# A change to a kernel

A Trainium2 kernel in Tile. Each change is traced through the code before it is run; then its result is given, and at the end why.

## The inputs

From the reference program:

~~~python
D_MODEL = 1024
BATCH = 1
SEQ = 512
DEPTH = 1
GRID_W = 64
NA_HEADS = 16
NA_HEAD_DIM = 64
ATTN_W = NA_HEADS * NA_HEAD_DIM
WIN_R = 8
WIN_C = 16
SSD_EXPAND = 2
D_INNER = SSD_EXPAND * D_MODEL
SSD_HEAD_DIM = 64
SSD_HEADS = D_INNER // SSD_HEAD_DIM
SSD_GROUPS = 8
HEADS_PER_GROUP = SSD_HEADS // SSD_GROUPS
D_STATE = 128
CONV_K = 5
CHUNK = 128
CONV_CH = D_INNER + 2 * SSD_GROUPS * D_STATE
NORM_GROUP = D_INNER // SSD_GROUPS
D_FF = 4 * D_MODEL
N_BRANCH = 2
N_IN = 3 * ATTN_W + D_INNER + CONV_CH + 2 * SSD_HEADS + N_BRANCH * D_MODEL
DN_ALPHA = (2 * DEPTH) ** 0.25
DN_BETA = (8 * DEPTH) ** -0.25
LN_EPS = 1e-5
RMS_EPS = 1e-5
kernel_name = "hybrid_natten_ssd_deepnorm_encoder"
~~~

The reference program's inputs, by name, type and shape:

~~~text
x: float32 [1, 512, 1024]
ln0_g: float32 [1024]
ln0_b: float32 [1024]
w_in: float32 [1, 1024, 11328]
conv_w: float32 [1, 5, 4096]
conv_b: float32 [1, 4096]
a_log: float32 [1, 2, 32]
dt_bias: float32 [1, 2, 32]
d_skip: float32 [1, 32]
ssd_norm_w: float32 [1, 2048]
rpb: float32 [1, 16, 15, 31]
w_attn_br: float32 [1, 1024, 1024]
w_ssd_br: float32 [1, 2048, 1024]
b_gate: float32 [1, 2048]
w_o: float32 [1, 1024, 1024]
ln1_g: float32 [1, 1024]
ln1_b: float32 [1, 1024]
w_ff1: float32 [1, 1024, 4096]
w_ff2: float32 [1, 4096, 1024]
ln2_g: float32 [1, 1024]
ln2_b: float32 [1, 1024]
~~~

## The kernel

This version passes the check below. Parts that the changes do not touch are left out, as marked.

~~~python
import heapq
import random
from contextlib import ExitStack
import numpy as np
import concourse.bass as bass
import concourse.tile as tile
from concourse import mybir
from concourse._compat import with_exitstack
F32 = mybir.dt.float32
F32R = mybir.dt.float32r
I32 = mybir.dt.int32
AF = mybir.ActivationFunctionType
# ... lines 13 to 16 left out
S = 512
D = 1024
NT = S // P
# ... lines 20 to 34 left out
BANKS = {"mm": 2, "tr": 2, "cb": 1, "yd": 1, "so": 2}
# ... lines 36 to 52 left out
LN0_BANKS = (("tr", "tr", "yd", "so"), ("tr", "tr", "yd", "tr"))
# ... lines 54 to 90 left out
class Plan:
# ... lines 92 to 94 left out
        self.tags, self.ops, self.tiles = tags, [], {}
# ... lines 96 to 113 left out
    def order(self, nudges=()):
# ... lines 115 to 134 left out
            o["tiles"] = sorted({k[0] for k in o["r"] + o["w"] if k[0] in self.tiles})
            for t in o["tiles"]:
# ... lines 137 to 139 left out
        first = {t: u[0] for t, u in users.items()}
        fixed = {}
        for t, u in users.items():
            tag = self.tiles[t].tag
            if tag in ("mm", "ws", "wh", "wl"):
                fixed.setdefault(tag, []).append(t)
        for tag, ts in fixed.items():
            ts.sort(key=lambda t: first[t])
            for a, b in zip(ts, ts[self.tags[tag]:]):
                pred[first[b]].update(users[a])
# ... lines 150 to 173 left out
        held = set()
# ... lines 175 to 184 left out
        waiting = [i for i in range(n) if not deg[i]]
# ... lines 186 to 192 left out
        while done < n:
# ... lines 194 to 203 left out
                for x in ops[i]["tiles"]:
# ... lines 205 to 218 left out
                    for x in o["tiles"]:
# ... lines 220 to 231 left out
                for x in o["tiles"]:
# ... lines 233 to 253 left out
            assert events or done >= n, "the plan is stuck"
# ... lines 255 to 260 left out
        at = {i: p for p, i in enumerate(order)}
        pred = [set(p) for p in self.pred]
        slots = {g: [None] * c for g, c in self.tags.items()}
        for i in order:
            for x in ops[i]["tiles"]:
# ... lines 266 to 280 left out
        for _ in range(n):
# ... lines 282 to 321 left out
def encoder_layer(ctx, tc, x, w_in, w_attn_br, w_ssd_br, w_o, w_ff1, w_ff2, pcols, rows64,
# ... lines 323 to 325 left out
        if dbg is not None and name in dbg:
            nc.sync.dma_start(dbg[name], ap)
    cp = ctx.enter_context(tc.tile_pool(name="cp", bufs=1))
    wp = ctx.enter_context(tc.tile_pool(name="wp", bufs=2))
    dp = ctx.enter_context(tc.tile_pool(name="dp", bufs=1, space=DRAM))
    psx = ctx.enter_context(tc.tile_pool(name="psx", bufs=1, space=PSUM))
    def split_weights(parts, nk, ncol, name, hi, lo, eng=nc.vector, pool=None, after=None):
        st = (pool or wp).tile([P, nk, ncol], F32, tag="ws", name=f"ws_{name}")
# ... lines 334 to 351 left out
            hi, lo = [pool.tile([P, nk, ncol], F32R, tag=n, name=f"{n}_{name}") for n in ("wh", "wl")]
# ... lines 353 to 386 left out
    ge = tc.tile_pool(name="ge", bufs=1, side="right", reuse_waits="tile")
# ... lines 388 to 400 left out
    def to_channels(xn, t0, nt, gcol, bcol, dsth, dstl, keep, name):
        for k in range(KD):
            tp = psx.tile([P, nt, P], F32, tag="tr", bufs=BANKS["tr"], name=f"tp_{name}_{k}")
# ... lines 404 to 412 left out
    def project(ps, w, col, width=P):
        wh, wl = w
        for k in range(KD):
            ins = mm3(ps, wh[:, k, col : col + width], wl[:, k, col : col + width], hTh[:, k, :],
                      hTl[:, k, :], k == 0, k == KD - 1)
        return ins
    def by_dir(t, c, g):
        return t[:, c, :].rearrange("p (d h) -> p d h", d=2)[:, :, g * HPG : (g + 1) * HPG]
    plan = Plan({"mm": BANKS["mm"], "tr": BANKS["tr"], "cb": BANKS["cb"], "yd": BANKS["yd"],
                 "so": BANKS["so"], "ws": 2, "wh": 2, "wl": 2, "cv": 6, "sz": 1, "btok": 1, "xtok": 1,
# ... lines 423 to 425 left out
    def bank(name, tag, shape):
        return plan.tile(name, tag, psx, shape, F32)
    def local(name, tag, shape, dtype=F32):
        return plan.tile(name, tag, sbp, shape, dtype)
    def slab(name, parts, nk, ncol, engs, shift=0):
        ws = plan.tile(f"ws_{name}", "ws", wp, [P, nk, ncol], F32)
        wh, wl = [plan.tile(f"{n}_{name}", n, wp, [P, 2112], F32R, lambda t: wide(t, nk, shift))
                  for n in ("wh", "wl")]
        c = 0
        keys = []
        for j, (src, r0, c0, n) in enumerate(parts):
            op("SP", 4.0 * n / ncol, lambda src=src, r0=r0, c0=c0, n=n, c=c: nc.sync.dma_start(
                ws()[:, :, c : c + n],
                src[r0 : r0 + nk * P, c0 : c0 + n].rearrange("(k p) c -> p k c", p=P)),
               r=[("behind", 0)], w=[(ws.name, j)], at=4.8 if name == "x0" else 4.4)
# ... lines 441 to 452 left out
    def load(key, us, dst, source, at=0.0):
        op("SP", us, lambda: nc.sync.dma_start(dst() if callable(dst) else dst, source),
           r=() if key[0] in (xts[0].name, xts[1].name) else [("behind", 0)], w=[key], at=at)
    xts = [plan.tile(f"xt{t}", "bc", sbp, [P, D], F32) for t in range(NT)]
    xns = [plan.tile(f"xn{t}", "gt", gep, [P, D], F32) for t in range(NT)]
# ... lines 458 to 462 left out
    op("POOL", 0.2, lambda: nc.gpsimd.tensor_copy(xts[2]()[:1, :1], xts[0]()[:1, :1]),
       r=[(xts[0].name, 0)], w=[(xts[2].name, 0), ("behind", 0)])
# ... lines 465 to 521 left out
    dtps = bank("ps_dt", "cb", [P, S])
# ... lines 523 to 525 left out
    for half in range(2):
        sl = slice(half * 256, (half + 1) * 256)
        tps = [bank(f"tp_h0_{half}_{i}", b, [P, 2, 2, P]) for i, b in enumerate(LN0_BANKS[half])]
# ... lines 529 to 565 left out
    op("SP", 1.1, load_cst, r=[("behind", 0)], w=[("cst", 0)], at=5.0)
# ... lines 567 to 581 left out
    tpd = bank("tp_dt", "tr", [P, NT, 64])
# ... lines 583 to 642 left out
    pcs = bank("pcs", "cb", [P, 2, NT, 64])
# ... lines 644 to 648 left out
    for d, (tri, tag) in enumerate(((tri_f, "yd"), (tri_b, "yd"))):
        pt = bank(f"ps_acsT{d}", tag, [P, S])
# ... lines 651 to 670 left out
        wh, wl = w
# ... lines 672 to 679 left out
    def conv(g, i, ps, ct):
        acc = local(f"cv{g}_{i}", "cv", [P, S])
        def tap(j):
            return pc[:, PC_CW + ct * 5 + j : PC_CW + ct * 5 + j + 1]
        op("ACT", 0.78, lambda: nc.scalar.activation(acc(), ps(), AF.Identity,
                                                     bias=pc[:, PC_CB + ct : PC_CB + ct + 1],
                                                     scale=tap(2)), r=[(ps.name, 0), (ps.name, 1)],
           w=[(acc.name, 0)])
        for j in (0, 1, 3, 4):
# ... lines 689 to 691 left out
            op("DVE", 0.75, lambda j=j, o=o, n=n: nc.vector.scalar_tensor_tensor(
                out=acc()[:, o], in0=ps()[:, n], scalar=tap(j), in1=acc()[:, o], op0=ALU.mult,
                op1=ALU.add), r=[(ps.name, 0), (ps.name, 1), (acc.name, 0)], w=[(acc.name, 0)])
        op("ACT", 0.64, lambda: nc.scalar.activation(acc(), acc(), AF.Silu), r=[(acc.name, 0)],
           w=[(acc.name, 0)], table="silu")
        return acc
    def ssd_project(g, wb, wx):
        parts = ((wb, 0, 16 + g), (wb, P, 24 + g), (wx, 0, 2 * g), (wx, P, 2 * g + 1))
        if g:
            out = []
            for i, (w, col, ct) in enumerate(parts):
                ps = bank(f"ps_x{g}_{i}", "mm", [P, S])
# ... lines 704 to 706 left out
        pss = [bank(f"ps_x0_{i}", tag, [P, S]) for i, tag in enumerate(("mm", "mm", "so", "so"))]
# ... lines 708 to 719 left out
    def z_project(g):
        wh, wl = slab(f"z{g}", [(w_in, 0, OFF_Z + g * 256, 256)], KD, 256, (nc.gpsimd, nc.gpsimd), 16)
        sz = local(f"sz{g}", "sz", [P, NT, 256])
        for c2 in range(2):
            ps = bank(f"ps_z{g}_{c2}", "mm", [P, 2, 256])
# ... lines 725 to 746 left out
    def ssd(g, bT, cT, x0, x1):
        xT = (x0, x1)
        hs = slice(g * HPG, (g + 1) * HPG)
        tpb = bank(f"tp_b{g}", "tr", [P, NT, P])
# ... lines 751 to 757 left out
        cb = bank(f"cb{g}", "cb", [P, NT, P])
        def f_cb():
            for c in range(NT):
                sl = slice(c * P, (c + 1) * P)
                nc.tensor.matmul(cb()[:, c, :], bT()[:, sl], cT()[:, sl], start=True, stop=True)
        op("PE", 0.9, f_cb, r=[(bT.name, 0), (cT.name, 0), ("amd", 0)], w=[(cb.name, 0)])
        xtok = local(f"xtok{g}", "xtok", [P, NT, 256])
        for c2 in range(2):
            tpx = bank(f"tp_x{g}_{c2}", "tr", [P, 2, 256])
# ... lines 767 to 778 left out
        for c in range(NT):
            op("DVE", 0.37, lambda c=c: nc.vector.tensor_tensor_reduce(
                out=junk(), in0=cb()[:, c, :], in1=ident, scale=1.0, scalar=0.0, op0=ALU.mult,
                op1=ALU.add, accum_out=cbd()[:, c : c + 1]), r=[(cb.name, 0)],
# ... lines 783 to 810 left out
        st = bank(f"st{g}_03", "so", [P, 2, 256])
# ... lines 812 to 819 left out
        for step, (src, dst, si, di) in enumerate((((2, 3), (4, -1), (2, 5), (4, 3)),
                                                   ((4, -1), (6, -5), (4, 3), (6, 1)))):
            st_ = bank(f"st{g}_{step}", "so", [P, 2, 256])
# ... lines 823 to 835 left out
        for c2 in range(2):
            cs = slice(2 * c2, 2 * c2 + 2)
            yd = bank(f"yd{g}_{c2}", "yd", [P, 2, 256])
            for c in (2 * c2, 2 * c2 + 1):
# ... lines 840 to 852 left out
                op("DVE", 0.69, lambda c=c, bc=bc: nc.vector.tensor_tensor(
                    out=bc()[:, 1], in0=bc()[:, 1], in1=cb()[:, c : c + 1, :].to_broadcast([P, HPG, P]),
                    op=ALU.mult), r=[(bc.name, 1), (cb.name, 0)], w=[(bc.name, 1)])
# ... lines 856 to 865 left out
            for c in (2 * c2, 2 * c2 + 1):
                ds = [d for d in range(2) if (c, d) not in ((0, 0), (3, 1))]
                yo = bank(f"yo{g}_{c}", "so", [P, 2, 256])
# ... lines 869 to 892 left out
    def gated_norm(g, yz, sz):
# ... lines 894 to 919 left out
        for _ in range(3):
# ... lines 921 to 938 left out
        for i in range(2):
            tpy = bank(f"tp_y{g}_{i}", "tr", [P, NT, P])
# ... lines 941 to 952 left out
    def ssd_branch(g, yh, yl):
        wh, wl = slab(f"sbr{g}", [(w_ssd_br, g * 256, 0, D)], 2, D, SBR_ENG)
        for d in range(KD):
            ps = bank(f"ps_sbr{g}_{d}", "mm", [P, S])
# ... lines 957 to 969 left out
    def behind(ins, other, why):
        tc.add_manual_dep(ins.ins, other.ins.name, mybir.DependencyInfo(
            mybir.DependencyClass.Sync, mybir.DependencyReason.DATA), reason=why)
    def merge_gates(d2, br, tags=None, after=None):
        wg = weights([(w_in, 0, OFF_G + br * D + d2 * 256, 256)], KD, 256, f"g{d2}_{br}")
        gt = gep.tile([P, 2, S], F32, tag="gt", bufs=4, name=f"gt{d2}_{br}")
        sig = []
        for j in range(2):
            d = 2 * d2 + j
            tag = tags[j] if tags else "mm"
# ... lines 980 to 983 left out
        if tags:
            for x in sig if after else sig[:1]:
                behind(x, after or done, "one change of the table")
        return gt
    def gate_ops(d2, br):
        wg = slab(f"g{d2}_{br}", [(w_in, 0, OFF_G + br * D + d2 * 256, 256)], KD, 256,
                  (nc.vector, nc.vector))
        gt = plan.tile(f"gt{d2}_{br}", "gt", gep, [P, 2, S], F32)
        for j in range(2):
            d = 2 * d2 + j
            ps = bank(f"ps_g{d}_{br}", "mm", [P, S])
# ... lines 995 to 1040 left out
    for s in range(2):
        pss = [psx.tile([P, 512], F32, tag=tag, bufs=BANKS[tag], name=f"ps_v{s}_{b}")
               for b, tag in enumerate(("so", "tr", "so", "tr"))]
# ... lines 1044 to 1057 left out
    at = tc.tile_pool(name="at", bufs=1, reuse_waits="tile")
# ... lines 1059 to 1069 left out
    for pr in range(NH // 2):
        wqk = weights([(w_in, 0, OFF_Q + pr * P, P), (w_in, 0, OFF_K + pr * P, P)], KD, 256, f"qk{pr}")
        psq = psx.tile([P, S], F32, tag="mm", bufs=BANKS["mm"], name=f"ps_q{pr}")
# ... lines 1073 to 1083 left out
        psk = psx.tile([P, S], F32, tag="mm", bufs=BANKS["mm"], name=f"ps_k{pr}")
# ... lines 1085 to 1093 left out
        for hh in range(2):
# ... lines 1095 to 1116 left out
            for m2 in range(2):
                pss = psx.tile([P, 2, 256], F32, tag="so", bufs=BANKS["so"], name=f"pss{h}_{m2}")
# ... lines 1119 to 1139 left out
            for b2 in range(2):
                tp = psx.tile([P, 2, 2, P], F32, tag="tr", bufs=BANKS["tr"], name=f"tp_p{h}_{b2}")
# ... lines 1142 to 1172 left out
        elif pr > 3:
            for k in (2 * (pr - 4), 2 * (pr - 4) + 1):
                ins = high(k)
    gates.append([merge_gates(1, 0, ("cb", "mm")), merge_gates(1, 1, ("mm", "cb"), last)])
# ... lines 1177 to 1180 left out
    for k in range(KD):
        low = nc.vector.tensor_tensor(out=aTl[k], in0=aT[:, k], in1=aTh[:, k].bitcast(F32),
                                      op=ALU.subtract)
        if 2 <= k < 6:
            behind(low, spread, "the last head's weights")
    ya = app.tile([P, KD, S], F32, tag="aT", name="ya")
    for d2 in range(4):
        wa = weights([(w_attn_br, 0, d2 * 256, 256)], KD, 256, f"abr{d2}",
                     nc.vector if d2 else nc.gpsimd,
                     after=(high_t.ins, high_t.ins) if d2 == 1 else None)
        tag = ("so", "mm")[d2 % 2]
        pss = [psx.tile([P, S], F32, tag=tag, bufs=BANKS[tag], name=f"ps_abr{2 * d2 + j}")
               for j in range(2)]
        def steps(j, ks, parts):
            ins = []
            for k in ks:
                w = [t[:, k, j * P : (j + 1) * P] for t in wa]
                for p, (u, v) in enumerate(((w[0], aTh[:, k, :]), (w[1], aTh[:, k, :]), (w[0], aTl[k]))):
                    if p in parts:
                        ins.append(nc.tensor.matmul(pss[j], u, v, start=k + p == 0,
                                                    stop=k == KD - 1 and p == 2))
            return ins
# ... lines 1203 to 1205 left out
        else:
            for j in range(2):
                steps(j, range(6), (0, 1))
            for j in range(2):
                behind(steps(j, range(6), (2,))[0], last, "the last head")
# ... lines 1211 to 1232 left out
    for d2 in range(4):
# ... lines 1234 to 1236 left out
        for j in range(2):
# ... lines 1238 to 1240 left out
            if d2 == 0:
                behind(gy, vdone, "the values")
# ... lines 1243 to 1254 left out
        r = gep.tile([P, D], F32, tag="gt", bufs=4, name=f"row{i}")
        nc.sync.dma_start(r, ln_rows[i].partition_broadcast(P))
        return r
    row1 = [row(2), row(3)]
# ... lines 1259 to 1261 left out
    fp = ctx.enter_context(tc.tile_pool(name="fp", bufs=1, reuse_waits="tile"))
    h1Th = fp.tile([P, KD, S], F32R, tag="h1Th", name="h1Th")
    h1Tl = fp.tile([P, KD, S], F32R, tag="h1Tl", name="h1Tl")
    acc = [fp.tile([P, D], F32, name=f"acc{t}") for t in range(NT)]
    h0.update({t: first_norm(t, acc[t], nc.gpsimd) for t in (2, 3)})
    w3p = ctx.enter_context(tc.tile_pool(name="w3", bufs=1, reuse_waits="tile"))
# ... lines 1268 to 1280 left out
        return [pool.tile(shape, F32R, tag=n, name=f"{n}_{name}") for n in ("wh3", "wl3")]
# ... lines 1282 to 1292 left out
    for t2 in range(2):
        toks = (2 * t2, 2 * t2 + 1)
        for c in range(2):
            cs = slice(c * 512, (c + 1) * 512)
            tag = ("mm", "so")[c]
# ... lines 1298 to 1305 left out
        if t2:
            early = []
            for s in range(2):
                w1 = weights([(w_ff1, 0, s * 256, 256)], KD, 256, f"f1_0_{s}", shift=16)
                for j in range(2):
                    tag = ("so", "yd", "cb", "so")[2 * s + j]
# ... lines 1312 to 1314 left out
        for t in toks:
            layer_norm_core(epp, h0[t], acc[t], f"1_{t}")
        if not t2:
            h1a = [gep.tile([P, 4, 256], F32, tag="gt", bufs=4, name=f"h1a{i}") for i in range(2)]
        keep = [h1b[:, k] if t2 else h1a[k // 4][:, k % 4] for k in range(KD)]
        to_channels([acc[t] for t in toks], toks[0], 2, PC_G1, PC_B1, h1Th, h1Tl, keep, f"h1_{t2}")
# ... lines 1321 to 1340 left out
    fap = ctx.enter_context(tc.tile_pool(name="fa", bufs=1, reuse_waits="tile"))
    NQ = D_FF // D
    gep.tile([P, 56], F32, name="ge_pad")
    pairs = [[gep.tile([P, 4, 256], F32R, tag="gt", bufs=4, name=f"sq{n}_{i}") for n in "hl"]
             for i in range(2)]
# ... lines 1346 to 1357 left out
    banks = [("so", "so"), ("yd", "cb"), ("tr", "tr")]
# ... lines 1359 to 1363 left out
    def ff2_strassen(h, q0, r2):
        np_ = len(r2)
        begun, made, fetched, first = set(), [0], [0], []
# ... lines 1367 to 1370 left out
        def block(name, i, n, c):
            t = raw(f"{h}_{name}_{c}")
            load = nc.gpsimd.dma_start(t, rows(i, n, c))
            if fetched[0] < 3 and h == 0:
                tc.add_manual_dep(load.ins, begin.ins.name, mybir.DependencyInfo(
                    mybir.DependencyClass.Sync, mybir.DependencyReason.DATA),
                    reason="behind the first quarter's squares")
# ... lines 1378 to 1383 left out
        def split(hi, lo, src):
            for x, k in zip(src, halves):
# ... lines 1386 to 1388 left out
                if first:
                    behind(low, first[-1], "the difference of squares first")
            first.clear()
            return hi, lo
        def left(name, c, x, y=None):
            def part(m, i, k):
                o = i * np_ + c
                return r2[o // 2][:, o % 2 * 4 : o % 2 * 4 + 4][:, k, m * 256 : (m + 1) * 256]
# ... lines 1397 to 1399 left out
                for i, k in enumerate(halves):
                    diff = nc.vector.tensor_tensor(out=t[:, k], in0=src[i], in1=part(*y, k),
                                                   op=ALU.subtract)
                src = [t[:, k] for k in halves]
            pair = pairs[made[0] % len(pairs)]
            made[0] += 1
            both = split(*pair, src)
            if y is not None:
                first.append(diff)
            return both
        def right(name, c, x):
            return split(*parts(f"f2_{h}_{name}_{c}", [P, 4, 512]), x)
        def product(n, ls, rs, *sums):
            pss = [psx.tile([P, 512], F32, tag=t, bufs=BANKS[t], name=f"ps_f2_{h}_{n}_{j}")
                   for j, t in enumerate(banks[made[0] // np_ % 3])]
            for c in range(np_):
                l, r = ls(c), rs(c)
                for k in range(4):
                    for j in range(2):
                        mm3(pss[j], l[0][:, k, j * P : (j + 1) * P], l[1][:, k, j * P : (j + 1) * P],
                            r[0][:, k], r[1][:, k], c + k == 0, c == np_ - 1 and k == 3)
                if c == np_ - 1:
                    for x in sums:
                        into(pss, *x)
                yield
        def into(pss, m, n, op=ALU.add):
            cs = slice(n * 512, (n + 1) * 512)
            for j, ps in enumerate(pss):
                o = acc[2 * m + j][:, cs]
                if q0 == 0 and (m, n) not in begun:
                    nc.vector.scalar_tensor_tensor(out=o, in0=o, scalar=ALPHA, in1=ps, op0=ALU.mult,
                                                   op1=op)
                else:
                    nc.vector.tensor_tensor(out=o, in0=o, in1=ps, op=op)
            begun.add((m, n))
        def total(name, x, y):
            return lambda c: right(name, c, plus(block(name, *x, c), *y, c))
        sub = ALU.subtract
        yield from product(3, lambda c: left("3", c, (0, 0)), total("3", (0, 1), (1, 1)),
                           (0, 1), (1, 1))
        yield from product(6, lambda c: left("6", c, (1, 0), (0, 0)), total("6", (0, 0), (0, 1)),
                           (1, 1))
        yield from product(2, lambda c: left("2", c, (1, 0), (1, 1)),
                           lambda c: right("2", c, block("2", 0, 0, c)), (1, 0), (1, 1, sub))
        yield from product(4, lambda c: left("4", c, (1, 1)), total("4", (1, 0), (0, 0)),
                           (1, 0), (0, 0))
        b11 = []
        def right1(c):
            if not c:
                b11.extend(block("5", 1, 1, i) for i in range(np_))
            t = raw(f"{h}_1_{c}")
            x = [t[:, k] for k in halves]
            for i in range(2):
                nc.scalar.activation(x[i], b11[c][i], AF.Copy, scale=-1.0)
            return right("1", c, plus(x, 0, 0, c))
        yield from product(1, lambda c: left("1", c, (0, 0), (1, 1)), right1, (1, 1), (0, 0))
        yield from product(5, lambda c: left("5", c, (0, 0), (0, 1)),
                           lambda c: right("5", c, b11[c]), (0, 0), (0, 1, sub))
        yield from product(7, lambda c: left("7", c, (0, 1), (1, 1)), total("7", (1, 0), (1, 1)),
                           (0, 0))
    def pair_weights(fq, s):
        ws = wp.tile([P, KD, 256], F32, tag="ws", name=f"ws_f1_{fq}_{s}")
        nc.sync.dma_start(ws, w_ff1[:, fq * D + s * 256 : fq * D + (s + 1) * 256].rearrange(
            "(k p) c -> p k c", p=P))
        (ah, al), (bh, bl) = [[t.rearrange("p k c -> p (k c)").rearrange(
            "p (b k c) -> p b k c", b=4, k=4) for t in parts(f"f1{x}_{fq}_{s}", [P, KD, 256])]
            for x in "ab"]
        w4 = ws.rearrange("p (h k) (n c) -> p h n k c", h=2, n=2)
        b11, b12, b21, b22 = w4[:, 0, 0], w4[:, 0, 1], w4[:, 1, 0], w4[:, 1, 1]
        def both(hi, lo, src):
            nc.scalar.activation(hi, src, AF.Copy)
            nc.vector.tensor_tensor(out=lo, in0=src, in1=hi.bitcast(F32), op=ALU.subtract)
        def diff(eng, out, x, y):
            eng.tensor_tensor(out=out, in0=x, in1=y, op=ALU.subtract)
        both(ah[:, 0:2], al[:, 0:2], w4[:, :, 0])
        both(ah[:, 2], al[:, 2], b22)
        diff(nc.vector, b11, b12, b11)
        diff(nc.gpsimd, b12, b22, b12)
        diff(nc.vector, b22, b22, b11)
        diff(nc.gpsimd, b21, b21, b22)
        both(bh[:, 0:2], bl[:, 0:2], w4[:, 0])
        both(bh[:, 2:4], bl[:, 2:4], w4[:, 1])
        return (ah, al), (bh, bl)
    def ff1_pair(fq, s, a, b):
        def bank(name, tag):
            return psx.tile([P, 2, 256], F32, tag=tag, bufs=BANKS[tag], name=f"ps_f1{name}_{fq}_{s}")
        def plain(i, j):
            return [t[:, 4 * j : 4 * j + 4, i * 256 : (i + 1) * 256] for t in (h1Th, h1Tl)]
        def product(o, w, b, x):
            for k in range(4):
                mm3(o, w[0][:, b, k], w[1][:, b, k], x[0][:, k], x[1][:, k], not k, k == 3)
        sums4 = list(zip(sh, sl))
        u = gep.tile([P, 4, 256], F32, tag="gt", bufs=4, name=f"u_{fq}_{s}")
        out = r2[fq][:, 2 * s : 2 * s + 2].rearrange("p f t -> p (f t)").rearrange("p (q t) -> p q t", q=4)
        p1, p26, p43, p75 = bank("1", "mm"), bank("26", "mm"), bank("43", "so"), bank("75", "tr")
        m1 = fap.tile([P, S], F32, tag="rl", bufs=2, name=f"m1_{fq}_{s}")[:, :256]
        m75, x75 = u[:, 0:2], u[:, 2:4]
        product(p1[:, 0], a, 0, plain(0, 0))
        nc.scalar.activation(m1, p1[:, 0], AF.Copy)
        product(p26[:, 0], a, 1, plain(0, 1))
        product(p43[:, 1], a, 2, sums4[3])
        product(p75[:, 1], b, 0, sums4[0])
        product(p75[:, 0], b, 1, sums4[2])
        ins = nc.scalar.activation(m75, p75, AF.Copy)
        product(p26[:, 1], b, 3, sums4[1])
        nc.vector.tensor_tensor(out=out[:, 0:4:3], in0=p26, in1=m1.unsqueeze(1).to_broadcast([P, 2, 256]),
                                op=ALU.add)
        nc.gpsimd.tensor_tensor(out=x75, in0=m75, in1=out[:, 3:4].to_broadcast([P, 2, 256]), op=ALU.add)
        nc.gpsimd.tensor_tensor(out=out[:, 3], in0=x75[:, 1], in1=m75[:, 0], op=ALU.add)
        product(p43[:, 0], b, 2, plain(1, 1))
        nc.vector.tensor_tensor(out=out[:, 1:3], in0=p43, in1=x75, op=ALU.add)
        flat = out.rearrange("p q t -> p (q t)")
        nc.scalar.activation(flat, flat, AF.Relu)
        nc.scalar.activation(flat, flat, AF.Square)
        return ins
    def ff1_tile(fq, f, last):
        s, j = f // 2, f % 2
        if fq == 0 and s < 2:
            w1, ps = early[f]
            ff1_half(w1, j, ps, 1)
        else:
            if j == 0:
                slab[0] = split_weights([(w_ff1, 0, fq * D + s * 256, 256)], KD, 256, f"f1_{fq}_{s}",
                                        *parts(f"f1_{fq}_{s}", [P, KD, 256]))
            w1 = slab[0]
            ps = psx.tile([P, S], F32, tag="mm", bufs=BANKS["mm"], name=f"ps_f1_{fq}_{f}")
            for k in range(KD):
                mm3(ps, w1[0][:, k, j * P : (j + 1) * P], w1[1][:, k, j * P : (j + 1) * P],
                    h1Th[:, k, :], h1Tl[:, k, :], k == 0, k == KD - 1)
        rl = fap.tile([P, S], F32, tag="rl", bufs=2, name=f"rl{fq}_{f}")
        nc.scalar.activation(rl, ps, AF.Relu)
        if last:
            nc.vector.tensor_tensor(out=rl, in0=rl, in1=ps, op=ALU.mult)
            nc.scalar.activation(gh[:, f, :], rl, AF.Copy)
            return nc.vector.tensor_tensor(out=gl[:, f, :], in0=rl, in1=gh[:, f, :].bitcast(F32),
                                           op=ALU.subtract)
        return nc.scalar.activation(r2[fq][:, f, :], rl, AF.Square)
    slab = [None]
    def squares(name, dtype=F32):
        return fap.tile([P, KD, S], dtype, tag="r2", bufs=2, name=name)
    def third_squares(name, shape=[P, KD, S], dtype=F32):
        return ffp.tile(shape, dtype, tag="r2c", bufs=1, name=name)
# ... lines 1542 to 1570 stand in the diff
    for _ in run:
        pass
    gh, gl = squares("gh", F32R), squares("gl", F32R)
    run = ff2_strassen(1, 2, r2[2:])
    for f in range(0, KD, 2):
        ff1_tile(3, f, True)
        ff1_tile(3, f + 1, True)
        for _ in range(2):
            next(run, None)
    r0 = (NQ - 1) * D
    rest = third_squares("w2_4", [P, 2, 4, 512], F32R)
    slabs = [[split_weights([(w_ff2, r0 + k0 * P, i * 512, 512)], 4, 512, f"f2_3_{i}_{k0}", *x)
              for k0, x in y] for i, y in enumerate((
                  ((0, [fap.tile([P, 4, 512], F32R, tag="wr", bufs=2, name=f"w2{n}_0") for n in "hl"]),
                   (4, [rest[:, n] for n in range(2)])),
                  ((0, parts("f2_3_1_0", [P, 4, 512])), (4, parts("f2_3_1_4", [P, 4, 512])))))]
    row2 = [row(4), row(5)]
    for t in range(NT):
        ends = (0, 512, 768, D) if t == NT - 1 else (0, 512, D)
        st = ffp.tile([P, len(ends) - 1, 6], F32, tag=f"ln2_st{len(ends)}", bufs=2, name=f"ln2_st{t}")
        for i, (c0, c1) in enumerate(zip(ends, ends[1:])):
            ps = psx.tile([P, c1 - c0], F32, tag="mm", bufs=BANKS["mm"], name=f"ps_f2_3_{t}_{i}")
            cs = slice(c0 % 512, c0 % 512 + c1 - c0)
            for k0, w2 in zip((0, 4), slabs[c0 // 512]):
                ff2(ps, t, w2[0][:, :, cs], w2[1][:, :, cs], k0)
            nc.vector.tensor_tensor(out=acc[t][:, c0:c1], in0=ps, in1=acc[t][:, c0:c1], op=ALU.add)
            nc.vector.bn_stats(st[:, i, :], acc[t][:, c0:c1])
        mv = ffp.tile([P, 2], F32, tag="ln2_mv", bufs=2, name=f"ln2_mv{t}")
        nc.vector.bn_aggr(mv, st)
        r = root(ffp, mv[:, 1:2], f"2_{t}")
        for c in range(2):
            cs = slice(c * 512, (c + 1) * 512)
            nc.vector.scalar_tensor_tensor(out=acc[t][:, cs], in0=acc[t][:, cs], scalar=mv[:, 0:1],
                                           in1=row2[0][:, cs], op0=ALU.subtract, op1=ALU.mult)
        for i, (c0, c1) in enumerate(zip(ends, ends[1:])):
            nc.vector.scalar_tensor_tensor(out=acc[t][:, c0:c1], in0=acc[t][:, c0:c1], scalar=r,
                                           in1=row2[1][:, c0:c1], op0=ALU.mult, op1=ALU.add)
            (nc.scalar if i == 1 else nc.sync).dma_start(out[t * P : (t + 1) * P, c0:c1], acc[t][:, c0:c1])
    ge.__exit__(None, None, None)
def constants():
    i = np.arange(P)
    c = np.zeros((P, CC_N), np.float32)
    c[:, CC_ID : CC_ID + P] = np.eye(P)
    c[:, CC_TF : CC_TF + P] = i[:, None] <= i[None, :]
    c[:, CC_TB : CC_TB + P] = i[:, None] >= i[None, :]
    qi = 15 - i % 16
    for half in range(2):
        j = half * 16 + i % 16
        d = j[None, :] - qi[:, None]
        ok = (d >= 0) & (d <= 15)
        c[:, CC_MI + half * P : CC_MI + (half + 1) * P] = np.where(ok, 0.0, -1e30)
        ok = np.broadcast_to((qi[:, None] >= 8) == (half == 0), (P, P))
        c[:, CC_M0 + half * P : CC_M0 + (half + 1) * P] = np.where(ok, 0.0, -1e30)
    lm = np.broadcast_to((i[None, :] < i[:, None])[:, None, :], (P, HPG, P)).astype(np.int32)
    return c, np.ascontiguousarray(lm)
def lay_out(inp):
    def cols(v, n):
        return v.reshape(n, P).T
    a = {k: np.asarray(v) for k, v in inp.items()}
    cw = a["conv_w"][0].reshape(5, CT, P).transpose(2, 1, 0).reshape(P, CT * 5)
    pcols = np.concatenate(
        [cw, cols(a["conv_b"][0], CT), cols(a["b_gate"][0], 16), cols(a["ssd_norm_w"][0], 16),
         cols(a["ln0_g"], KD), cols(a["ln0_b"], KD), cols(a["ln1_g"][0], KD),
         cols(a["ln1_b"][0], KD)], axis=1)
    c, lm = constants()
    arrays = {
        "x": a["x"][0], "w_in": a["w_in"][0], "w_attn_br": a["w_attn_br"][0],
        "w_ssd_br": a["w_ssd_br"][0], "w_o": a["w_o"][0], "w_ff1": a["w_ff1"][0],
        "w_ff2": a["w_ff2"][0], "pcols": pcols,
        "rows64": np.concatenate([a["dt_bias"].reshape(1, 64), a["a_log"].reshape(1, 64)]),
        "d_skip": a["d_skip"][0],
        "ln_rows": np.stack([a["ln0_g"], a["ln0_b"], a["ln1_g"][0], a["ln1_b"][0], a["ln2_g"][0],
                             a["ln2_b"][0]]),
        "rpb_pad": np.pad(a["rpb"][0], ((0, 0), (0, 0), (8, RPB_W - 39))),
        "consts": c, "lmask": lm,
    }
    return {k: np.ascontiguousarray(v) for k, v in arrays.items()}
def kernel(**inputs):
    import concourse.bacc as bacc
    from concourse.bass_utils import run_bass_kernel_spmd
# ... lines 1651 to 1660 left out
~~~

## The check

Each version is built for the chip and then run in the instruction-level simulator with its race detector on. The run must end, and the outputs must be finite and agree with the reference within bounds. A version can fail by a data race, a semaphore race, a deadlock, NaN or inf, wrong values, a read of memory that it has not written, or a refusal by the build. The simulator fills memory that was never written with NaN and refuses most reads of bytes that still belong to an earlier tile. Tile gives a tile its slot at its first write; tiles of one tag take their slots in the order in which the code first writes them, while other ready work may be reordered; a deadlock over slots is found when the kernel is built. The race detector takes semaphore waits and drains, with what follows from them, as order. Queue order serves between TensorE's matmuls and transposes, except in the row-tile case below; on another engine it does not order a compute instruction's write after an earlier compute instruction's read, whatever the distance. It also counts as data races, when nothing orders them, two engines on one PSUM bank and 32-partition quadrant, reads included; two matmuls from different row tiles of one tiling mode into one bank and quadrant; and two Pool instructions in which different Q7 cores both read or both write the same 16 partitions, the cores being counted from each operand's start partition. A wait on an engine's compute instruction covers its earlier compute instructions. Most reads of SBUF or PSUM bytes last written under another tensor's name are refused, padding included.

## Change 1, to the kernel above

~~~diff
--- before.py
+++ after.py
@@ -1542,29 +1542,31 @@
     r2 = [squares(f"r2_{fq}") for fq in (1, 0)][::-1]
     fap.tile([P, S], F32, tag="rl", bufs=2, name="rl_place")
     fap.tile([P, 4, 512], F32, tag="wr", bufs=2, name="wr_place")
-    def affine(t, i):
-        return nc.vector.tensor_tensor(out=acc[t], in0=acc[t], in1=row1[i], op=(ALU.mult, ALU.add)[i])
+    def affine(t, i, first):
+        aff = nc.vector.tensor_tensor(out=acc[t], in0=acc[t], in1=row1[i], op=(ALU.mult, ALU.add)[i])
+        tc.add_manual_dep(aff.ins, first.ins.name, mybir.DependencyInfo(
+            mybir.DependencyClass.Sync, mybir.DependencyReason.DATA), reason="behind the first channels")
     for f in range(6):
-        ins = ff1_tile(0, f, False)
-        if f == 4:
-            fifth = ins
+        ff1_tile(0, f, False)
     order = [(0, 3), (1, 0), (1, 1), (1, 2), (1, 3)]
     ready = pair_weights(*order[0])
+    run = ff2_strassen(0, 0, r2)
     for n, (fq, s) in enumerate(order):
         w = ready
         if n + 1 < len(order):
             ready = pair_weights(*order[n + 1])
+        else:
+            next(run)
         ins = ff1_pair(fq, s, *w)
         if n == 1:
             begin = ins
-        for t, i in ((n - 1, 0), (n - 1, 1)) if n else ():
-            aff = affine(t, i)
+        for i in range(2) if n < 4 else ():
+            affine(n, i, ins)
     sp.__exit__(None, None, None)
     ffp = ctx.enter_context(tc.tile_pool(name="ffp", bufs=1, reuse_waits="tile"))
     r2.append(third_squares("r2_2"))
-    run = ff2_strassen(0, 0, r2[:2])
     for f in range(0, KD, 2):
-        for _ in range(3):
+        for _ in range(3 if f else 2):
             next(run)
         ff1_tile(2, f, False)
         ff1_tile(2, f + 1, False)
~~~

### Trace

1. The hunk in the diff's order.
 - `affine(t, i, first)` now adds a Sync dependency from each affine instruction to `first`; it touches `acc[t]`, `row1[i]` and semaphores that Tile makes.
 - `fifth` goes; `ff1_tile(0, f, False)` for f = 0..5 stays.
 - `run = ff2_strassen(0, 0, r2)` moves up before the pair loop, with the list itself in place of `r2[:2]`.
 - In the last trip (n = 4), `next(run)` takes the place of the missing look-ahead, before `ff1_pair(1, 3)`. It touches the `pairs` tiles (tag "gt"), two PSUM tiles of product 3, raw blocks and split weights.
 - The affines run for n = 0..3 on `acc[n]`, behind the `ins` of the same trip, where before they ran for n = 1..4 on `acc[n - 1]`.
 - The first trip of the f loop pulls two steps in place of three.

2. Affines. Trips n = 0, 1, 2, 3 give `affine(n, 0, ins)` and `affine(n, 1, ins)`, so `acc[0]` to `acc[3]` each get the multiplication, then the addition, as before. `first` is `ins = nc.scalar.activation(m75, p75, AF.Copy)` of the same trip, and nothing in the printed `ff1_pair` reads `acc` or `row1`, so the new edge points backward only. All eight are written before `next(run)` at n = 4, so `into` reads finished rows. This closes on `for i in range(2) if n < 4 else ()`.

3. Does the list argument alter `np_`? `ff2_strassen` is a generator, so `np_ = len(r2)` runs at the first `next`, which is at n = 4, before `r2.append(third_squares("r2_2"))`. The length is then 2, so `np_` = 2. Inside `part`, `o = i * np_ + c` reaches at most 3, so `r2[o // 2]` reaches index 1; the later third entry is never indexed. The name `begin`, read in `block`, is bound at n = 1. Both close.

4. Step counts. Seven products with two yields each make 14 steps. Before, f = 0, 2, 4, 6 pulled 3 each, or 12, and the tail `for _ in run` drained the rest. Now the pulls are 1 + 2 + 3 + 3 + 3 = 12. The count agrees.

5. What does the first step read? Product 3 with c = 0 uses `left("3", 0, (0, 0))`: o = 0, so `r2[0][:, 0:4]`. Those channels come from `ff1_tile(0, 0..3)`, all written earlier. With c = 1, o = 1, so `r2[0][:, 4:8]`, from `ff1_tile(0, 4..5)` and `ff1_pair(0, 3)`, whose `out` is `r2[0][:, 6:8]`. Neither step needs `r2[1]`, which `ff1_pair(1, 3)` is still to finish. No unwritten read here.

6. PSUM slots. In `product`, `pss` comes from `banks[made[0] // np_ % 3]` with `made[0]` = 0: `("so", "so")`. BANKS gives "so" 2 slots, so `ps_f2_0_3_0` and `ps_f2_0_3_1` take both. Their first writes are the `mm3` calls of c = 0, and the yield comes with the group open: `stop` is at `c == np_ - 1 and k == 3`, and `into` reads them only at c = 1. So both slots are held until the second step's matmuls and the DVE additions of `into` are done.

7. Next in code order is `ff1_pair(1, 3)`. It has `bank("43", "so")`, first written by `product(p43[:, 1], a, 2, sums4[3])`. Tiles of one tag are first written in code order, so p43 comes third after the two product tiles and needs one of their slots. Its other tiles are "mm", "mm" and "tr", not in question. So p43 waits for step c = 1 of product 3, whose instructions stand later in the code. Can those go ahead? Other ready work may be reordered, and step 5 shows that their squares are ready, so this alone does not settle it; the operands of c = 1 have to be followed.

8. The operands of c = 1. `left("3", 1, ...)` takes `pairs[made[0] % len(pairs)]` with `made[0]` = 1, so `pairs[1]`: tiles `sqh_1` and `sql_1`, tag "gt", `bufs=4`. Their first write is in this `split`, since c = 0 wrote only `pairs[0]`. The body of `split` is partly left out, but it returns `hi, lo`, the operands of `mm3`, so both must be written before the matmuls.

9. Slots of "gt" around n = 4, in order of first write:
 - `u_0_3`, `u_1_0`, `u_1_1`, `u_1_2`, each released when its pair ends;
 - `sqh_0`, `sql_0`, first written in the new `next(run)`;
 - `u_1_3`, first written by `ins = nc.scalar.activation(m75, p75, AF.Copy)`;
 - `sqh_1`, `sql_1`, first written in the second step.
 The rows of `row1` share the tag and are free once the last affine has run. `sqh_0` and `sql_0` are reused by name at made = 2, 4, ... through the whole generator, so their slots are held far beyond this point. That is 2 slots, and `u_1_3` makes 3. `sqh_1` and `sql_1` would make 5 against 4. One of the last two must wait for the release of `u_1_3`.

10. When is `u_1_3` released? Its last reader is `nc.vector.tensor_tensor(out=out[:, 1:3], in0=p43, in1=x75, op=ALU.add)`, with `x75 = u[:, 2:4]`. That reads p43, so it cannot run before p43 is written.

11. The circle: p43 needs a "so" slot; that needs the end of product 3's group; that needs the matmuls of c = 1; those need both `sqh_1` and `sql_1`; one of those needs the slot of `u_1_3`; that needs the addition that reads p43. Does another order open it? If `pairs[1]` took its slots before `u_1_3`, the four pair tiles would fill the tag to the end of the generator, `u_1_3` would get none, and the last squares of `r2[1]`, which later products read through `part` (product 6's (1, 0)), would never be made. So no order of ready work opens it.

12. Was the circle there before? `run` was first pulled after the pair loop, so every `u` stood before all `pairs` tiles and p43 stood before `ps_f2_0_3_*`; with nothing of the generator between, both tags were released forward. The look-ahead `pair_weights(*order[n + 1])` is unaltered.

13. Remaining places. `sp.__exit__` and `ffp` come after the first step; the first step's tiles are from `gep` and the PSUM pool or pools whose choice (`raw`, `parts`) is in left-out lines, so nothing is claimed there. No new operand form is introduced: the affines stay on VectorE with two SBUF inputs.

14. Weighing: numbers, counts and coverage of `r2` hold. The slot circle between "so" (2) and "gt" (4) rests on printed bounds and does not depend on the schedule, and it arises when slots are given, before anything runs. The forecast is a deadlock over slots, found when the kernel is built.

Verdict before the run: it deadlocks (chance of passing: 4 in 100).

### Result

The version deadlocked.

~~~text
DeadlockException: Deadlock detected!
Tile ps_f143_1_3_8929 (needed by I-8957, InstMatmult from kernel.py::358) is waiting for a slot of tag 'so' of pool 'psx' (bufs=2); all of that tag's slots are held by ps_f2_0_3_0_8886, ps_f2_0_3_1_8887.
Tile w2r_0_2_0_9230 (needed by I-9231, InstDMACopy from kernel.py::1373) is waiting for a slot of tag 'ws' of pool 'wp' (bufs=2); all of that tag's slots are held by w2r_0_3_1_9033, ws_f1_2_0_9116.
Tile wh3_f2_0_3_1_9037 (needed by I-9039, InstActivation from kernel.py::1386) is waiting for a slot of tag 'wh3' of pool 'w3' (bufs=1); all of that tag's slots are held by wh3_f1a_1_3_8770.
Tile sql_1_8219 (needed by I-9030, InstTensorTensor from kernel.py::1387) is waiting for a slot of tag 'gt' of pool 'ge' (bufs=4); all of that tag's slots are held by sqh_0_8216, sqh_1_8218, sql_0_8217, u_1_3_8926.
Tile w2r_0_2_1_9269 (needed by I-9270, InstDMACopy from kernel.py::1373) is waiting for a slot of tag 'wr' of pool 'fa' (bufs=2); all of that tag's slots are held by w2r_0_6_0_9080, w2r_0_6_1_9185.
Tile wh_f1_2_0_9114 (needed by I-9118, InstActivation from kernel.py::344) is waiting for a slot of tag 'wh' of pool 'wp' (bufs=2); all of that tag's slots are held by wh_f1b_1_3_8772, wh_f2_0_6_0_9084.
If the tiles on a line above must be live at the same time, raise bufs= for their tag or give some of them another tag.
  line 1659, in kernel: with tile.TileContext(nc, schedule_with_timeline_sim=True) as tc:
~~~

## Trying a fix

Step 11 found this circle: `ps_f143_1_3` lacks a "so" slot, held by `ps_f2_0_3_0` and `ps_f2_0_3_1`; `sql_1` lacks the "gt" slot of `u_1_3`. Product 3 needs banks outside `ff1_pair`'s tags; swapping `banks`' first two entries gives "yd" and "cb", keeping the early step.

~~~diff
--- before.py
+++ after.py
@@ -1356,5 +1356,5 @@
         return pool.tile([P, 4, 512], F32, tag=tag, bufs=2, name=f"w2r_{name}")
     halves = (slice(0, 2), slice(2, 4))
-    banks = [("so", "so"), ("yd", "cb"), ("tr", "tr")]
+    banks = [("yd", "cb"), ("so", "so"), ("tr", "tr")]
     def ff2(ps, t, wh, wl, k0):
         ts_ = slice(t * P, (t + 1) * P)
~~~

`ps_f143_1_3` then finds "so" free of product 3, its addition releases `u_1_3`, and `sql_1` gets that slot. "yd" and "cb" were last used by `early`, finished in the first tiles; each output still fills one bank. Product 6 takes "so" only after p43 in code order. The waits named on "ws", "wr", "wh" and "wh3" likely resolve with the circle; left-out lines of `raw` and `parts` and a hidden race keep some risk. Chance of passing: 86 in 100.

The patched version passed the check.

The run confirms the repair for the simulator's check, with no second fault behind the circle; the patched version was not run on a chip. The patch cures the fault and adds no manual dependency. The early `next(run)` and the earlier affines stay; product 3 now takes "yd" and "cb", product 6 "so", in both runs of `ff2_strassen`. The forecast guessed at the left-out lines of `raw` and `parts`.

## Why change 1 failed

The deciding rule is Tile's, as the check states it and the message applies it: tiles of one tag are first written in code order, and a slot is kept until its tile's last use. Before the change, `run` was first pulled after the pair loop, so `ff1_pair(1, 3)` finished with its "so" and "gt" tiles without needing any later step of product 3.

On a chip. The build stops while the instructions are being ordered, so no program exists and nothing reaches a chip.

The trace in hindsight. Steps 6 to 11 reached the real circle, and step 9's count of 5 "gt" tiles against 4 is borne out by the message. Step 11 is false in one detail: "the last squares of `r2[1]`, which later products read through `part` (product 6's (1, 0))". There i = 0, so `o` is 0 or 1 and `r2[0]` is read; `r2[1]` needs i = 1, first in product 2's `(1, 1)`. The conclusion stands.

The trace missed a second closing of the circle over "wh3": c = 1 also waits for the one slot that the pair's weights `wh3_f1a_1_3` hold, and their last use is `product(p43[:, 1], a, 2, sums4[3])`. The patched version opens this closing too, since p43 no longer waits. The lines in which `parts` chooses the pool are left out, and step 13 claimed nothing there. Step 8 leaned on a partly left-out `split`; the message confirms that `sql_1` is written by a `tensor_tensor` at the second step.

To carry over. When a generator's step is pulled ahead of other work and yields with PSUM groups open, count for each shared tag the slots it keeps across the yield, and check that the work placed between needs none of them before the next step can run.
